# A change to a kernel

A Trainium2 kernel in raw Bass. Each change is traced through the code before it is run; then its result is given, and at the end why.

## The inputs

From the reference program:

~~~python
D_MODEL = 1024
BATCH = 1
SEQ = 1024
DEPTH = 1
SSD_EXPAND = 2
SSD_D_INNER = SSD_EXPAND * D_MODEL
SSD_HEAD_DIM = 64
SSD_N_HEADS = SSD_D_INNER // SSD_HEAD_DIM
SSD_N_GROUPS = 4
SSD_HEADS_PER_GROUP = SSD_N_HEADS // SSD_N_GROUPS
SSD_D_STATE = 128
SSD_CONV_WIDTH = 4
SSD_CHUNK = 128
SSD_CONV_DIM = SSD_D_INNER + 2 * SSD_N_GROUPS * SSD_D_STATE
ATTN_HEAD_DIM = 64
ATTN_N_HEADS = D_MODEL // ATTN_HEAD_DIM
ATTN_N_KV_HEADS = 4
ATTN_REP = ATTN_N_HEADS // ATTN_N_KV_HEADS
ATTN_WINDOW = 128
ATTN_WIDTH = ATTN_N_HEADS * ATTN_HEAD_DIM
KV_WIDTH = ATTN_N_KV_HEADS * ATTN_HEAD_DIM
ROPE_THETA = 10000.0
FFN_D_FF = 2816
FFN_CONV_WIDTH = 3
NORM_EPS = 1e-6
IN_SIZES = (SSD_D_INNER, SSD_CONV_DIM, SSD_N_HEADS, ATTN_WIDTH, KV_WIDTH, KV_WIDTH, D_MODEL, D_MODEL)
IN_PROJ_DIM = sum(IN_SIZES)
kernel_name = "hybrid_ssd_swa_sink_gated_convffn"
~~~

The reference program's inputs, by name, type and shape:

~~~text
x: float32 [1, 1024, 1024]
positions: int32 [1, 1024]
norm_mix_pre_w: float32 [1, 1024]
w_in: float32 [1, 1024, 8736]
ssd_conv_w: float32 [1, 4, 3072]
ssd_conv_b: float32 [1, 3072]
ssd_dt_bias: float32 [1, 32]
ssd_a_log: float32 [1, 32]
ssd_d: float32 [1, 32]
ssd_norm_w: float32 [1, 2048]
ssd_w_out: float32 [1, 2048, 1024]
attn_sinks: float32 [1, 16]
attn_w_out: float32 [1, 1024, 1024]
w_mix_out: float32 [1, 1024, 1024]
norm_mix_post_w: float32 [1, 1024]
norm_ffn_pre_w: float32 [1, 1024]
ffn_w_up: float32 [1, 1024, 5632]
ffn_conv_w: float32 [1, 3, 5632]
ffn_conv_b: float32 [1, 5632]
ffn_w_down: float32 [1, 2816, 1024]
norm_ffn_post_w: float32 [1, 1024]
~~~

## The kernel

This version passes the check below. Parts that the changes do not touch are left out, as marked.

~~~python
from contextlib import ExitStack
import concourse.bass as bass
from concourse import mybir
P = 128
SEQ = 1024
D = 1024
KT = D // P
NT = SEQ // P
HALF = 512
INNER = 2048
NH = 32
NG = 4
HPG = NH // NG
HD = 64
GW = HPG * HD
# ... lines 16 to 25 left out
FF = 2816
FT = FF // P
EPS = 1e-6
# ... lines 29 to 40 left out
AX = mybir.AxisListType.X
# ... lines 42 to 52 left out
def hybrid_block_kernel(nc, A, out):
# ... lines 54 to 64 left out
    with ExitStack() as whole:
        def hold(ctx, name, shape, dt=F32):
            return ctx.enter_context(nc.sbuf_tensor(name, shape, dt))
        ident = hold(whole, "ident", [P, P])
# ... lines 69 to 88 left out
class Stage:
# ... lines 90 to 98 left out
    def sb(self, name, shape, dt=F32):
        return self.ctx.enter_context(self.nc.sbuf_tensor(f"{self.tag}_{name}", shape, dt))
    def ps(self, name, shape):
        return self.ctx.enter_context(self.nc.psum_tensor(f"{self.tag}_{name}", shape, F32))
    def sem(self, name):
        self.used.append(self.nc.alloc_semaphore(name=f"{self.tag}_{name}"))
        return self.used[-1]
# ... lines 106 to 110 left out
    def __init__(self, eng, sem, base=0):
        self.eng, self.sem, self.n, self.base = eng, sem, 0, base
# ... lines 113 to 116 left out
    def wait(self, n=None):
        self.eng.wait_ge(self.sem, self.base + (self.n if n is None else n))
def matmul3(pe, dst, s_hi, s_lo, m_hi, m_lo, first, last):
    pe.matmul(dst, s_hi, m_hi, start=first, stop=False)
    pe.matmul(dst, s_hi, m_lo, start=False, stop=False)
    return pe.matmul(dst, s_lo, m_hi, start=False, stop=last)
# ... lines 123 to 131 left out
class Carry:
    def __init__(self, nc, ctx):
        def hold(name, shape, dt=F32):
            return ctx.enter_context(nc.sbuf_tensor(name, shape, dt))
# ... lines 136 to 143 left out
        self.ps = ctx.enter_context(nc.psum_tensor("ps_zg", [P, 2, HALF], F32))
# ... lines 145 to 147 left out
        at = 0
        def part(of, n, pattern, **sizes):
# ... lines 150 to 157 left out
        at = 0
# ... lines 159 to 170 left out
        def sem(name):
            self.used.append(nc.alloc_semaphore(name=f"carry_{name}"))
            return self.used[-1]
# ... lines 174 to 186 left out
def front(nc, A, rows_s, acs_s, feat_s, tok_s, ident, utri, band, ones, consts_done, u_hi, u_lo,
# ... lines 188 to 192 left out
    with Stage(nc, "fr") as s:
# ... lines 194 to 201 left out
        w_raw, w_hi, w_lo = carry.g_raw, carry.g_hi, carry.g_lo
        ps_a = s.ps("ps_a", [P, SEQ])
        ps = (ps_a[:], carry.ps[:].rearrange("p a n -> p (a n)"))
# ... lines 205 to 240 left out
        hi_done, lo_done, product_done, tap_done, conv_own, conv_done, silu_done, turned, t_out = (
# ... lines 242 to 353 left out
                def do(ins):
                    own.did(ins)
                    own.wait()
# ... lines 357 to 398 left out
        def _(act):
# ... lines 400 to 405 left out
            def root(t):
                act.wait_ge(v_ready, t + 1)
                own.did(act.activation(stat[:, t, 2:3], stat[:, t, 1:2], ACT.Ln))
                own.wait()
                act.activation(stat[:, t, 3:4], stat[:, t, 2:3], ACT.Exp, scale=-0.5).then_inc(r0_ready, 1)
            def split_rows(h):
# ... lines 412 to 415 left out
                act.activation(row_w(c, 0)[:, k:k + 4], carry.row_raw(h), ACT.Copy).then_inc(rw_hi_done, 1)
            def split_u(t):
                act.wait_ge(t_done, t + 1)
                act.activation(u_hi[:, :, t * P:(t + 1) * P], ps_t[:], ACT.Copy).then_inc(u_hi_done, 1)
            def split(i, j):
                f = 2 * i + j
                act.wait_ge(w_in[j], 16 * (i + 1))
                act.activation(w_hi[:, j], w_raw[:, j], ACT.Copy).then_inc(hi_done, 1)
# ... lines 424 to 437 left out
            def table_u():
                act.wait_ge(ins_in, 64)
                act.activation(a_neg[:], alog[:], ACT.Exp).then_inc(a_ready, 1)
                act.wait_ge(u_need, 1)
                act.activation(t3[:], t2[:], ACT.Exp).then_inc(u_ready, 1)
            def table_exps():
# ... lines 444 to 446 left out
                act.activation(cdecay[:], tot[:], ACT.Exp).then_inc(exps_done, 1)
            def table_sin():
                act.wait_ge(ang_ready, 1)
                act.activation(sin_t[:], ang[:], ACT.Sin)
                act.activation(cos_t[:], m_t[:], ACT.Sin, scale=-1.0, bias=half_pi[:]).then_inc(exps_done, 1)
# ... lines 452 to 490 left out
            act.activation(carry.g_hi[:, 0], carry.g_raw[:, 0], ACT.Copy).then_inc(carry.g_hi_done, 1)
# ... lines 492 to 494 left out
            for k in range(KT):
                q = k // 2
                act.wait_ge(carry.z_in[q % 2], 16 * (q // 2 + 1))
                act.activation(carry.z_hi[:, k], carry.z_raw(q)[:, k % 2], ACT.Copy).then_inc(carry.z_hi_done, 1)
            act.wait_ge(carry.seg_min, 1)
            act.activation(carry.a_row[:, 0], carry.a_row[:, 0], ACT.Exp).then_inc(carry.decays_done, 1)
        @block.vector
        def _(dve):
            own = Chain(dve, dve_own)
            def variance(t):
                dve.wait_ge(sq_done, t + 1)
                dve.tensor_scalar(stat[:, t, 1:2], stat[:, t, 0:1], 1.0 / D, EPS, ALU.mult, ALU.add).then_inc(v_ready, 1)
# ... lines 507 to 530 left out
            def split(i, j):
                f = 2 * i + j
                dve.wait_ge(hi_done, f + 1)
                dve.tensor_tensor(w_lo[:, j], w_raw[:, j], w_hi[:, j].bitcast(F32), ALU.subtract).then_inc(lo_done, 1)
# ... lines 535 to 545 left out
            def by_tokens(i, j, first):
# ... lines 547 to 550 left out
                dve.tensor_copy(xt[:, j], ps_t[:]).then_inc(t_out, 1)
            table = Chain(dve, table_own)
            def do(ins):
                table.did(ins)
                table.wait()
            def table_dt():
# ... lines 557 to 560 left out
                dve.scalar_tensor_tensor(t2[:], mx[:], -2.0, t1[:], ALU.mult, ALU.add).then_inc(u_need, 1)
# ... lines 562 to 662 left out
        def _(pe):
# ... lines 664 to 688 left out
            def turn(f, j, first):
# ... lines 690 to 692 left out
                else:
                    pe.wait_ge(t_out, f)
# ... lines 695 to 754 left out
def mixers(nc, A, rows_s, acs_s, feat_s, tok_s, gate_s, o_s, y_s, ident, utri, band, u_hi, u_lo,
           dt_v, acs, ea, decay, cdecay, cos_t, sin_t, carry):
    R2 = HD // 2
    with Stage(nc, "mx") as s:
# ... lines 759 to 768 left out
        kept = carry.raw[:, 0, 0:GW]
# ... lines 770 to 792 left out
        ps_d = s.ps("ps_d", [P, HALF])
        ps_e = s.ps("ps_e", [P, HALF])
        ps_f = s.ps("ps_f", [P, HALF])
# ... lines 796 to 819 left out
        def _(sp):
# ... lines 821 to 834 left out
            def load_z(g, q):
                place = carry.z_late[:, 2 * q - 4:2 * q - 2] if q >= 2 else carry.z_raw(q)
                sp.dma_start(place, A["w_z"][g, :, 2 * q:2 * q + 2]).then_inc(z_in[q % 2], 16)
# ... lines 838 to 880 left out
        def _(pool):
            def group(g, first, last):
                own = Chain(pool, pool_own, g * OWN)
                heads = slice(g * HPG, (g + 1) * HPG)
                def do(ins):
                    own.did(ins)
                    own.wait()
                def rotate(c):
# ... lines 889 to 898 left out
                    pool.tensor_tensor(qr[:, :, R2:HD], m1[:], m2[:], ALU.add).then_inc(rotated, 1)
# ... lines 900 to 904 left out
                for c in range(NT):
# ... lines 906 to 933 left out
                    pool.tensor_tensor(seg[:], (carry.a_row[:, 0] if opening else seg[:]),
                                       cbm[:].unsqueeze(1).to_broadcast([P, HPG, P]), ALU.mult).then_inc(mix_ready, 1)
# ... lines 936 to 952 left out
        def _(act):
            def split_o(k):
# ... lines 955 to 957 left out
                act.activation(carry.o_part(0, k), carry.o_raw[:, k], ACT.Copy).then_inc(o_hi_done, 1)
            def gate_tile(g, c, first):
# ... lines 960 to 963 left out
                act.activation(g_out[:, j], ps_g[:], ACT.Copy).then_inc(gate_out, 1)
                act.wait_ge(gate_out, n + 1)
                act.dma_start(gate_s[4 * g + c // 2, :, j * HALF:(j + 1) * HALF], g_out[:, j]).then_inc(g_stored[j], 16)
            def outputs(g, c, opening, then=()):
# ... lines 968 to 971 left out
                act.activation(y_t[:, j], ps_e[:].rearrange("p (a n) -> p a n", a=4), ACT.Copy).then_inc(y_out, 1)
# ... lines 973 to 975 left out
                act.activation(o_t[:, j], ps_f[:, 0:2 * P].rearrange("p (a n) -> p a n", a=2), ACT.Copy).then_inc(o_out, 1)
# ... lines 977 to 984 left out
            def split_z(g, k):
# ... lines 986 to 988 left out
                act.activation(z_hi[:, k], raw, ACT.Copy).then_inc(z_hi_done, 1)
            def split_gate(w, use):
                act.wait_ge(g_in[w], 16 * (use + 1))
                act.activation(g_hi[:, w], g_raw[:, w], ACT.Copy).then_inc(g_hi_done, 1)
            def group(g, first, last):
                for c in range(NT):
# ... lines 995 to 999 left out
                    act.activation(silu[:], ps_z[:], ACT.Exp, scale=-1.0).then_inc(z_exp_done, 1)
# ... lines 1001 to 1004 left out
                    act.activation(k_t[:, j], ps_a[:, 2 * P:3 * P], ACT.Copy).then_inc(q_ready, 1)
                    if not opening:
                        act.wait_ge(seg_min, n + 1)
                        act.activation(seg[:], seg[:], ACT.Exp).then_inc(decays_done, 1)
# ... lines 1009 to 1011 left out
                    act.activation(silu[:], silu[:], ACT.Ln, bias=one[:]).then_inc(z_ln_done, 1)
                    act.wait_ge(z_ln_done, n + 1)
                    act.activation(silu[:], silu[:], ACT.Exp, scale=-1.0).then_inc(z_sig_done, 1)
# ... lines 1015 to 1017 left out
                    if last and c == NT - 2:
                        act.wait_ge(g_in[1], 16 * (KT + 1))
                        act.activation(carry.out_hi[:], g_raw[:, 1], ACT.Copy).then_inc(out_w_hi_done, 1)
# ... lines 1021 to 1036 left out
                    act.activation(sink_e[:], mx[:, 1], ACT.Exp).then_inc(sink_done, 1)
# ... lines 1038 to 1053 left out
                    act.activation(p_t[:, :, 0:b], ps_s[:].rearrange("p a b (k n) -> p (a b) k n", n=P)[:, :, 0:b],
                                   ACT.Copy).then_inc(p_ready, 1)
# ... lines 1056 to 1058 left out
                    act.activation(stat[:, 2:3], stat[:, 1:2], ACT.Ln).then_inc(act_own, 1)
                    act.wait_ge(act_own, n + 1)
                    act.activation(stat[:, 3:4], stat[:, 2:3], ACT.Exp, scale=-0.5).then_inc(r0_ready, 1)
# ... lines 1062 to 1071 left out
        def _(dve):
# ... lines 1073 to 1082 left out
            def group(g, first, last):
                own = Chain(dve, dve_own, g * OWN)
                heads = bass.ds(g * HPG, HPG)
                def do(ins):
                    own.did(ins)
                    own.wait()
                for c in range(NT):
# ... lines 1090 to 1099 left out
                    dve.tensor_tensor(cbm[:], ps_d[:, 0:P], utri[:], ALU.mult).then_inc(cbm_ready, 1)
# ... lines 1101 to 1137 left out
                    if c == 0:
                        dve.wait_ge(state_done, (NT - 1) * g + 1)
                        dve.tensor_copy(state[:], ps_f[:]).then_inc(state_ready, 1)
                    elif c < NT - 1:
                        do(dve.tensor_tensor(heads_of(kept[:]), heads_of(state[:]), bcast(cdecay[:, c, heads], HD), ALU.mult))
                        dve.wait_ge(state_done, (NT - 1) * g + c + 1)
                        dve.tensor_tensor(state[:], kept[:], ps_f[:], ALU.add).then_inc(state_ready, 1)
# ... lines 1145 to 1156 left out
                    dve.tensor_tensor(xd[:], ps_d[:], xd[:], ALU.add).then_inc(y2_ready, 1)
# ... lines 1158 to 1166 left out
                    dve.tensor_scalar(stat[:, 1:2], stat[:, 0:1], 1.0 / GW, EPS, ALU.mult, ALU.add).then_inc(v_ready, 1)
# ... lines 1168 to 1183 left out
        def _(pe):
# ... lines 1185 to 1245 left out
            def group(g, first, last_group):
                for c in range(NT):
# ... lines 1248 to 1261 left out
                    pe.matmul(ps_d[:, 0:P], bc_f[:, j, 0], bc_f[:, j, 1], start=True, stop=True).then_inc(cb_done, 1)
# ... lines 1263 to 1279 left out
                    if c < NT - 1:
# ... lines 1281 to 1283 left out
                        pe.matmul(ps_f[:], b_tok[:, j], xdec[:], start=True, stop=True).then_inc(state_done, 1)
# ... lines 1285 to 1293 left out
                    for r in range(REP):
                        for b in range(keys // P):
                            last = pe.transpose(ps_s[:, r // 2, r % 2, b * P:(b + 1) * P], sc[:, r, b * P:(b + 1) * P], ident[:])
# ... lines 1297 to 1306 left out
def late(nc, A, gate_s, o_s, y_s, x2_s, ff_s, out, ident, carry):
    TAPS = 3
    BLK = ((0, 5), (5, 6), (11, 6), (17, 5))
    NBK = len(BLK)
    PB = 2 * NBK
    PAIRS = KT // 2
    TH = NT // 2
# ... lines 1314 to 1317 left out
    LAST = FT - 1
    with Stage(nc, "lt") as s:
        def at(name, kb, shape, dt=F32):
            return nc.alloc_sbuf_tensor_at(f"lt_{name}", shape, dt, offset=BASE + int(kb * 1024))
# ... lines 1322 to 1328 left out
        m_hi = [at(f"m_hi{k}", place[0], [P, D], F32R) for k, place in enumerate(m_places)]
        m_lo = [at(f"m_lo{k}", place[1], [P, D], F32R) for k, place in enumerate(m_places)]
        y_t = at("y_t", 144, [P, 3, D])
        sig = at("sig", 156, [P, 2, SEQ])
        post = at("post", 156, [P, D])
        pre = at("pre", 160, [P, D])
        merged = at("merged", 164, [P, KT, SEQ])
        x_t = merged[:, 0:2]
        w_raw = at("w_raw", 196, [P, 2, KT, P])
        w_raw2 = at("w_raw2", 148, [P, 2, KT, P])
        stat = at("stat", 204, [P, 2, NT, 6])
        cw = at("cw", 204.5, [P, FT, 2, TAPS + 1])
        ssq = at("ssq", 205.25, [P, 2, TH, KT])
        v, r0, tmp, r = (at(n, 204.375 + i / 32, [P, 2, TH]) for i, n in enumerate(("v", "r0", "tmp", "r")))
# ... lines 1343 to 1363 left out
        xc_a = at("xc_a", 164, [P, SEQ])
        fo = at("fo", 168, [P, SEQ])
        e_hi = at("e_hi", 172, [P, 4, HALF], F32R)
        e_lo = at("e_lo", 180, [P, 4, HALF], F32R)
        e_f = at("e_f", 180, [P, 4, HALF])
# ... lines 1369 to 1374 stand in the diff
        st_b = at("st_b", 188, [P, 4, HALF])
        st_1 = at("st_1", 80, [P, 4, HALF])
        st_u = at("st_u", 144, [P, 2, HALF])
        st_s = at("st_s", 108, [P, 2, HALF])
        st_r = at("st_r", 116, [P, 1, HALF])
        ps = s.ps("ps", [P, 3, D])
        ps_t = s.ps("ps_t", [P, KT, P])
        ps_f = ps_t[:].rearrange("p (j t) n -> p j t n", j=2)
        bank = [ps[:, n // 2, (n % 2) * HALF:(n % 2 + 1) * HALF] for n in range(6)]
        ps_p1, ps_p6, ps_p2, ps_p4, ps_p3, ps_p5 = bank
        ps_p7 = ps_t[:, 0:KT // 2].rearrange("p k n -> p (k n)")
        up_a, up_b = ps[:, 1], ps[:, 2]
        junk = ps[:, 1, 0:HALF]
# ... lines 1388 to 1403 left out
        c11_done, c12_done, c21_done, c22_done = (s.sem(n) for n in "c11_done c12_done c21_done c22_done".split())
        tap_a_done, tap_b_done, conv_a_own, conv_b_own, conv_a_done, conv_b_done, gelu_done, ff_done, ff_stored = (
            s.sem(n) for n in "tap_a_done tap_b_done conv_a_own conv_b_own conv_a_done conv_b_done gelu_done ff_done ff_stored".split())
        first_in, raw_in = s.sems("first_in", 2), s.sems("raw_in", 2)
        f_in, g_in = s.sems("f_in", 6), s.sems("g_in", 7)
# ... lines 1409 to 1414 stand in the diff
            s.sem(n) for n in "fsq_done fv_ready ln_done fr0_ready out_ready down_own".split())
        block = s.block()
        x_tiles = A["x"].rearrange("(t p) d -> t p d", p=P)
        out_tiles = out.rearrange("(t p) d -> t p d", p=P)
# ... lines 1419 to 1436 left out
        def merge_bank(n):
            return carry.ps[:].rearrange("p a n -> p (a n)") if n == 0 else ps[:, n % 2]
        def mix_slot(t):
            return (t + 2) % 3
        LO, HI = slice(0, KH), slice(KH, KT)
# ... lines 1442 to 1449 left out
        def raw(odd):
            tiles = w_raw if odd else w_raw2
# ... lines 1452 to 1460 left out
        def down_part(hi, k):
            if k < 4:
                ap = (e_lo, e_hi)[hi][:, k]
            elif k < 8:
                ap = a11[1 - hi][:, k - 4]
            elif k < 12:
                ap = s2[1 - hi][:, k - 8]
            elif k < 16:
                ap = s3[1 - hi][:, k - 12]
            elif k < 20:
                ap = a12[1 - hi][:, k - 16]
            else:
                ap = s4[1 - hi][:, k - 20]
            return ap.rearrange("p (a n) -> p a n", a=2)
        FIRST = ((0, e_f[:], 0), (4, h_f[:, 1, LO, 0:HALF], 1), (8, s2_f[:], 2), (12, h_f[:, 1, LO, HALF:SEQ], 3),
# ... lines 1476 to 1478 left out
        def group_of(groups, k):
            return max(n for n, g in enumerate(groups) if g[0] <= k)
# ... lines 1481 to 1488 left out
        def crossed(q):
            return q in (0, PAIRS - 1, PAIRS)
        def block_of(q, p):
            return (p // 2, p % 2) if crossed(q) else (p % NBK, p // NBK)
        def ends(q, j):
# ... lines 1494 to 1499 stand in the diff
            return prods[h][:, :, t * P:(t + 1) * P].rearrange("p (a b) c -> p a b c", a=2)
        def residual(h, t):
            return tokens_of(0, t) if h else row_tile(res[:, t])
        def row_tile(ap):
            return ap.rearrange("p (a b c) -> p a b c", a=2, b=4)
        @block.sync
        def _(sp):
            def load_merge(n):
                if n >= 4:
                    sp.wait_ge(w_lo_done, n - 3)
                sp.dma_start(w_raw[:, n % 2], merge_w(n)).then_inc(w_in[n % 2], 16)
# ... lines 1511 to 1535 left out
            def load_down(m):
                q, p = m // PB, m % PB
                b, j = block_of(q, p)
                k0, n = BLK[b]
# ... lines 1540 to 1544 left out
                sp.dma_start(w_raw[:, m % 2, 0:n], A["w_down"][2 * (q % PAIRS) + j, :, k0:k0 + n]).then_inc(dw_in[m % 2], 16)
# ... lines 1546 to 1554 left out
            for j in range(2):
                sp.wait_ge(w_lo_done, MERGE - 3 + j)
                sp.dma_start(w_raw[:, j], A["w_up"][j]).then_inc(first_in[j], 16)
# ... lines 1558 to 1582 left out
            sp.wait_ge(ff_done, FT)
            sp.dma_start(f_post[:], A["ffn_post_row"].partition_broadcast(P)).then_inc(post_in, 16)
            for m in range(8, 2 * PAIRS * PB):
                load_down(m)
            for t in range(TH):
                sp.wait_ge(out_ready, TH + t + 1)
                sp.dma_start(row_tile(out_tiles[TH + t]), tokens_of(1, t)).then_inc(late_stored, 16)
            sp.wait_ge(late_stored, 16 * TH)
        @block.gpsimd
        def _(pool):
            def sums(t):
                c = slice((t - TH) * P, (t - TH + 1) * P)
                pool.wait_ge(s3_ready, t - TH + 1)
                pool.wait_ge(s1_ready, t - TH + 1)
                pool.tensor_tensor(h0[:, LO, c], s1_f[:, :, c], h0[:, LO, c], ALU.subtract).then_inc(s2_ready, 1)
                pool.wait_ge(s2_ready, t - TH + 1)
# ... lines 1599 to 1633 left out
            for g in (0, 1, 2, 3, 5, 4):
                k, place, n = FIRST[g]
# ... lines 1636 to 1640 left out
                pool.dma_start(place, ff_s[k:k + place.shape[1], :, 0:HALF].rearrange("k p n -> p k n")).then_inc(f_in[g], 16)
            pool.wait_ge(product_done, N_PRODUCTS * LAST)
            pool.wait_ge(ff_done, FT)
            for g, (k, place) in enumerate(SECOND):
                pool.wait_ge(block_used, PB + 2 * g)
                pool.dma_start(place, ff_s[k:k + place.shape[1], :, HALF:SEQ].rearrange("k p n -> p k n")).then_inc(g_in[g], 16)
            for t in range(TH):
                pool.dma_start(res[:, t], x2_s[t]).then_inc(x2_in, 16)
            for t in range(TH):
                pool.wait_ge(out_ready, t + 1)
                pool.dma_start(row_tile(out_tiles[t]), tokens_of(0, t)).then_inc(out_stored, 16)
            pool.wait_ge(out_stored, 16 * TH)
            for t in range(TH):
                pool.dma_start(residual(1, t), row_tile(x2_s[TH + t])).then_inc(late_in, 16)
        @block.scalar
        def _(act):
            def rstd(t, n, src_ap, junk_ap):
                act.activation(junk_ap, src_ap, ACT.Square, accum_out=stat[:, n, t, 0:1]).then_inc(sq_done, 1)
                act.wait_ge(v_ready, 2 * t + n + 1)
                act.activation(stat[:, n, t, 2:3], stat[:, n, t, 1:2], ACT.Ln).then_inc(act_own, 1)
                act.wait_ge(act_own, 2 * t + n + 1)
                act.activation(stat[:, n, t, 3:4], stat[:, n, t, 2:3], ACT.Exp, scale=-0.5).then_inc(r0_ready, 1)
            def split_h(t):
                c = slice(t * P, (t + 1) * P)
                act.wait_ge(turned, t + 1)
                if t < TH:
                    act.activation(h0[:, :, c], ps_t[:], ACT.Copy).then_inc(h0_done, 1)
                    act.activation(h_hi[:, :, c], ps_t[:], ACT.Copy).then_inc(h_hi_done, 1)
                else:
                    act.activation(s1_f[:, :, (t - TH) * P:(t - TH + 1) * P], ps_t[:, HI], ACT.Copy).then_inc(a22_kept, 1)
                    act.activation(h_hi[:, HI, c], ps_t[:, HI], ACT.Copy).then_inc(h_hi_done, 1)
                    act.wait_ge(s3_ready, t - TH + 1)
                    act.activation(h_hi[:, LO, c], h_f[:, 1, LO, c], ACT.Copy).then_inc(s3_hi_done, 1)
            def split_op(n, i, odd, first):
# ... lines 1675 to 1681 left out
                act.activation(hi, src, ACT.Copy).then_inc(op_hi_done, 1)
            def keep_p1(i):
                act.wait_ge(c11_done, i)
                act.wait_ge(product_done, N_PRODUCTS * i - (N_PRODUCTS - 1))
                act.activation(p1[:], ps_p1, ACT.Copy).then_inc(p1_kept, 1)
            def tap_a(i, first):
# ... lines 1688 to 1690 left out
                act.activation(xc_a[:], up_a, ACT.Identity, scale=cw[:, bass.ds(i, 1), 1, TAPS - 1],
                               bias=cw[:, bass.ds(i, 1), 1, TAPS]).then_inc(tap_a_done, 1)
            def tap_b(i, first):
# ... lines 1694 to 1697 left out
                act.activation(xc_b[:], up_b, ACT.Identity, scale=cw[:, bass.ds(i, 1), 0, TAPS - 1],
# ... lines 1699 to 1710 left out
                tap_a(i, False)
                split_op(6, i + 1, next_odd, False)
            def split_down(m):
                n = BLK[block_of(m // PB, m % PB)[0]][1]
# ... lines 1715 to 1721 stand in the diff
                else:
                    act.wait_ge((g_in if h else f_in)[group_of(SECOND if h else FIRST, k)], 16)
# ... lines 1724 to 1733 stand in the diff
            def copy_out(q, j):
                f = 2 * q + j
                act.wait_ge(block_used, PB * q + ends(q, j))
                if f >= 2:
                    act.wait_ge(f_turned, f - 1)
# ... lines 1739 to 1749 stand in the diff
            def split_src(n):
                m = n - EARLY - RAW
                if m >= 0:
                    act.wait_ge(s_in[m % 3], 16 * (m // 3 + 1))
                act.activation(operand(n)[0], src_raw(n), ACT.Copy).then_inc(s_hi_done, 1)
# ... lines 1755 to 1757 left out
            def split_mix(k):
                act.wait_ge(m_in[k % 3], 16 * (k // 3 + 1))
                act.activation(m_hi[k][:], y_t[:, k % 3], ACT.Copy).then_inc(m_hi_done, 1)
            def split_merged(k):
                act.wait_ge(out_done, 2 * KT + k + 1)
                act.wait_ge(o_free, k + 1)
                act.activation(h_hi[:, k], merged[:, k], ACT.Copy).then_inc(c_hi_done, 1)
# ... lines 1765 to 1791 left out
            act.activation(a_hi[:], w_raw[:, 1], ACT.Copy).then_inc(first_hi_done, 1)
            act.wait_ge(first_in[0], 16)
            act.wait_ge(c_lo_done, KT)
            act.activation(b_hi[:], w_raw[:, 0], ACT.Copy).then_inc(first_hi_done, 1)
            for t in range(NT):
# ... lines 1797 to 1799 left out
                rstd(t, 0, ps[:, mix_slot(t)], y_t[:, t % 3])
# ... lines 1801 to 1805 left out
            act.activation(p1[:], ps_p2, ACT.Copy).then_inc(first_kept, 1)
            act.wait_ge(first_done, 3)
            act.activation(u2[:], ps_p3, ACT.Copy).then_inc(first_kept, 1)
            split_h(NT - 1)
            act.wait_ge(s2_ready, TH)
            act.activation(s2_hi[:], h0[:, LO], ACT.Copy).then_inc(sum_hi_done, 1)
# ... lines 1812 to 1814 left out
            act.activation(s1_hi[:], s1_f[:], ACT.Copy).then_inc(sum_hi_done, 1)
            for n in range(2, 4):
                split_op(n, 1, True, True)
            act.wait_ge(s4_ready, TH)
            act.activation(s4_hi[:], h0[:, HI], ACT.Copy).then_inc(sum_hi_done, 1)
# ... lines 1820 to 1855 left out
            for q in range(2 * PAIRS):
                for p in range(PB):
                    m = PB * q + p
                    if 6 <= m + 2 < 2 * PAIRS * PB:
                        split_down(m + 2)
                    if q == PAIRS - 1 and p % 2:
                        act.wait_ge(block_used, m + 1)
                        for k in range(BLK[p // 2][0], sum(BLK[p // 2])):
                            split_ff(1, k)
                    if q and p == 1:
                        squares(2 * q - 2) if crossed(q - 1) else None
                    if q and p == 3:
                        squares(2 * q - 1)
                        if q == PAIRS:
                            root(0)
                    if p == NBK + 2 and not crossed(q):
# ... lines 1872 to 1880 stand in the diff
            def do(ins):
                down.did(ins)
                down.wait()
            def rstd(t, n):
                dve.wait_ge(sq_done, 2 * t + n + 1)
                dve.tensor_scalar(stat[:, n, t, 1:2], stat[:, n, t, 0:1], 1.0 / D, EPS, ALU.mult, ALU.add).then_inc(v_ready, 1)
                dve.wait_ge(r0_ready, 2 * t + n + 1)
                newton(dve, own, stat[:, n, t, 3:4], stat[:, n, t, 1:2], stat[:, n, t, 4:5], stat[:, n, t, 5:6])
            def split_h(t):
                c = slice(t * P, (t + 1) * P)
                if t < TH:
# ... lines 1892 to 1894 left out
                n, e = t - TH + 1, slice((t - TH) * P, (t - TH + 1) * P)
                dve.wait_ge(turned, t + 1)
                if n == 1:
                    dve.wait_ge(h0_done, TH)
                dve.tensor_tensor(h_f[:, 1, LO, c], ps_t[:, LO], h0[:, LO, e], ALU.subtract).then_inc(s3_ready, 1)
                dve.wait_ge(a22_kept, n)
                dve.tensor_tensor(s1_f[:, :, e], ps_t[:, LO], s1_f[:, :, e], ALU.add).then_inc(s1_ready, 1)
# ... lines 1902 to 1912 left out
            def combine(i, product, dst, in_bank, other, sem):
                dve.wait_ge(product_done, N_PRODUCTS * i - (N_PRODUCTS - product))
                dve.tensor_tensor(dst, in_bank, other[:], ALU.add).then_inc(sem, 1)
# ... lines 1916 to 1933 left out
            def conv(i, j, xc, up, tap_done, conv_own, conv_done):
                dve.wait_ge(tap_done, i + 1)
                dve.scalar_tensor_tensor(xc[:, 1:SEQ], up[:, 0:SEQ - 1], cw[:, bass.ds(i, 1), j, 1],
                                         xc[:, 1:SEQ], ALU.mult, ALU.add).then_inc(conv_own, 1)
                dve.wait_ge(conv_own, i + 1)
                dve.scalar_tensor_tensor(xc[:, 2:SEQ], up[:, 0:SEQ - 2], cw[:, bass.ds(i, 1), j, 0],
                                         xc[:, 2:SEQ], ALU.mult, ALU.add).then_inc(conv_done, 1)
# ... lines 1941 to 1963 left out
                for n in range(4, 6):
                    split_op(n, i + 1, next_odd)
                conv_a(i)
                split_op(6, i + 1, next_odd)
# ... lines 1968 to 1996 stand in the diff
            def split_merge(n):
                dve.wait_ge(w_hi_done, n - 1)
                dve.tensor_tensor(w_lo[:, n % 2], w_raw[:, n % 2], w_hi[:, n % 2].bitcast(F32), ALU.subtract).then_inc(w_lo_done, 1)
            def split_src(n):
                hi, lo = operand(n)
# ... lines 2002 to 2009 left out
            def gate(n):
# ... lines 2011 to 2018 left out
                else:
                    dve.tensor_tensor(sig[:, j], sig[:, j], ps[:, j], ALU.mult).then_inc(scaled, 1)
                    dve.wait_ge(scaled, n - KT + 1)
                    dve.wait_ge(out_done, n - KT + 1)
                    dve.tensor_tensor(merged[:, f], merged[:, f], sig[:, j], ALU.add).then_inc(out_done, 1)
# ... lines 2024 to 2044 left out
            dve.tensor_tensor(a_lo[:], w_raw[:, 1], a_hi[:].bitcast(F32), ALU.subtract).then_inc(first_lo_done, 1)
            dve.wait_ge(first_hi_done, 2)
            dve.tensor_tensor(b_lo[:], w_raw[:, 0], b_hi[:].bitcast(F32), ALU.subtract).then_inc(first_lo_done, 1)
            dve.wait_ge(rows_in, 32)
            for t in range(NT):
                j, y = t % 2, y_t[:, t % 3]
                rstd(t, 0)
                dve.scalar_tensor_tensor(y, ps[:, mix_slot(t)], stat[:, 0, t, 5:6], post[:], ALU.mult, ALU.mult).then_inc(y_ready, 1)
                dve.wait_ge(y_ready, t + 1)
                dve.wait_ge(x_in[j], 16 * (t // 2 + 1))
                dve.tensor_tensor(x_t[:, j], x_t[:, j], y, ALU.add).then_inc(x2_ready, 1)
# ... lines 2056 to 2061 left out
            dve.tensor_tensor(ps_p2, ps_p4, p1[:], ALU.add).then_inc(c11_done, 1)
# ... lines 2063 to 2065 left out
            dve.tensor_tensor(ps_p3, ps_p5, u2[:], ALU.add).then_inc(c12_done, 1)
# ... lines 2067 to 2069 left out
            dve.tensor_tensor(ps_p4, ps_p1, p1[:], ALU.add).then_inc(c21_done, 1)
            for n in range(2):
                split_op(n, 1, True)
            dve.wait_ge(s2_ready, TH)
# ... lines 2074 to 2076 left out
            dve.tensor_tensor(ps_p5, ps_p6, u2[:], ALU.add).then_inc(c22_done, 1)
# ... lines 2078 to 2120 left out
            for q in range(2 * PAIRS):
                for p in range(PB):
                    m = PB * q + p
                    if 6 <= m + 2 < 2 * PAIRS * PB:
                        split_down(m + 2)
                    if q == PAIRS - 1 and p % 2:
                        for k in range(BLK[p // 2][0], sum(BLK[p // 2])):
                            split_ff(1, k)
                    if q and p == 1 and crossed(q - 1):
                        to_tokens(2 * q - 2)
                    if q and p == 3:
                        to_tokens(2 * q - 1)
                        if q == PAIRS:
                            down_rstd(0)
                            dve.wait_ge(x2_in, 16 * TH)
                    if p == NBK + 2 and not crossed(q):
# ... lines 2137 to 2148 stand in the diff
                pe.wait_ge(h_ready, t + 1)
                if t:
                    pe.wait_ge(h_lo_done, t)
                    pe.wait_ge(h0_done, min(t, TH))
                for k in range(KT):
                    last = pe.transpose(ps_t[:, k], y_t[:, t % 3, k * P:(k + 1) * P], ident[:])
                last.then_inc(turned, 1)
            def mix(t, k):
                for h in range(2):
                    last = matmul3(pe, ps[:, mix_slot(t), h * HALF:(h + 1) * HALF], h_hi[:, k, t * P:(t + 1) * P],
# ... lines 2159 to 2167 left out
            def pair(i, second):
# ... lines 2169 to 2184 left out
                if second:
                    pe.wait_ge(s1_ready, TH)
# ... lines 2187 to 2196 left out
                    pe.wait_ge(sum_lo_done, 3)
                product(ps_p3, b22, s4, True, True).then_inc(product_done, 1)
                op(5)
                pe.wait_ge(conv_a_done, i)
# ... lines 2201 to 2206 stand in the diff
                    pe.wait_ge(t_out, f - 1)
                    pe.wait_ge(fsq_done, f - 1)
                for t in range(TH):
                    last = pe.transpose(ps_f[:, f % 2, t], d_f[:, f % 2, t * P:(t + 1) * P], ident[:])
                last.then_inc(f_turned, 1)
# ... lines 2212 to 2265 left out
            pe.wait_ge(h_lo_done, TH)
# ... lines 2267 to 2277 left out
            pe.wait_ge(s3_lo_done, TH)
# ... lines 2279 to 2282 left out
            with pe.Fori(2, FT) as i:
                pair(i, False)
            for q in range(2 * PAIRS):
# ... lines 2286 to 2288 left out
                if q == 1:
                    pe.wait_ge(conv_b_done, FT)
                if q >= 2:
                    pe.wait_ge(f_out, 2 * q - 2)
                for p in range(PB):
                    m = PB * q + p
                    b, j = block_of(q, p)
                    pe.wait_ge(dw_lo_done, m + 1)
                    for k in range(BLK[b][0], sum(BLK[b])):
# ... lines 2298 to 2313 stand in the diff
    import numpy as np
    def tiles(w, width):
        k, n = w.shape
        return np.ascontiguousarray(w.reshape(k // P, P, n // width, width).transpose(2, 1, 0, 3))
    def columns(*rows):
# ... lines 2319 to 2322 left out
    w_up = ffn_w_up[0].reshape(D, 2, FT, P).transpose(0, 2, 1, 3).reshape(D, 2 * FF)
    conv = [r.reshape(2, FT, P) for r in (*ffn_conv_w[0], ffn_conv_b[0])]
    head_order = [(h % 2) * 2 + h // 2 for h in range(REP)]
    freq = (10000.0 ** (-np.arange(HD // 2, dtype=np.float32) * 2.0 / HD)).astype(np.float32)
    return {
# ... lines 2328 to 2343 left out
        "w_mix": np.ascontiguousarray(w_mix_out[0].reshape(KT, P, D).transpose(1, 0, 2)),
# ... lines 2345 to 2351 left out
def kernel(**inputs):
# ... lines 2353 to 2360 left out
    out = nc.dram_tensor("out", (SEQ, D), F32, kind="ExternalOutput").ap()
    hybrid_block_kernel(nc, aps, out)
    got = run_bass_kernel_spmd(nc, [arrays], core_ids=[0])
    return got.results[0]["out"].reshape(1, SEQ, D)
~~~

## The check

Each version is built for the chip and then run in the instruction-level simulator with its race detector on. The run must end, and the outputs must be finite and agree with the reference within bounds. A version can fail by a data race, a semaphore race, a deadlock, NaN or inf, wrong values, a read of memory that it has not written, or a refusal by the build. The simulator fills memory that was never written with NaN and refuses most reads of bytes that still belong to an earlier tile. The race detector takes semaphore waits and drains, with what follows from them, as order. Queue order serves between TensorE's matmuls and transposes, except in the row-tile case below; on another engine it does not order a compute instruction's write after an earlier compute instruction's read, whatever the distance. It also counts as data races, when nothing orders them, two engines on one PSUM bank and 32-partition quadrant, reads included; two matmuls from different row tiles of one tiling mode into one bank and quadrant; and two Pool instructions in which different Q7 cores both read or both write the same 16 partitions, the cores being counted from each operand's start partition. A wait on an engine's compute instruction covers its earlier compute instructions. Most reads of SBUF or PSUM bytes last written under another tensor's name are refused, padding included.

## Change 1, to the kernel above

~~~diff
--- before.py
+++ after.py
@@ -1369,6 +1369,7 @@
         d_hi = at("d_hi", 148, [P, 2, KT, P], F32R)
         d_lo = at("d_lo", 136, [P, 2, KT, P], F32R)
         d_f = at("d_f", 156, [P, 2, HALF])
+        d_kept = [(at(f"k{n}_hi", kb, [P, KT, P], F32R), at(f"k{n}_lo", kb + 4, [P, KT, P], F32R)) for n, kb in enumerate((80, 188))]
         f_post = at("f_post", 160, [P, D])
         res = at("res", 120, [P, TH, D])
         prods = at("prod0", 64, [P, KT, HALF]), at("prod1", 120, [P, KT, HALF])
@@ -1409,6 +1410,7 @@
         dw_in, dw_hi_done, dw_lo_done = s.sems("dw_in", 2), s.sem("dw_hi_done"), s.sem("dw_lo_done")
         post_in, x2_in, late_in, out_stored, late_stored = (
             s.sem(n) for n in "post_in x2_in late_in out_stored late_stored".split())
+        last_done = s.sem("last_done")
         block_used, f_hi_done, f_lo_done, f_out, f_turned, t_out = (
             s.sem(n) for n in "block_used f_hi_done f_lo_done f_out f_turned t_out".split())
         fsq_done, fv_ready, ln_done, fr0_ready, out_ready, down_own = (
@@ -1494,6 +1496,13 @@
             return PB if j else (PB - 1 if crossed(q) else NBK)
         def ps_d(q, j):
             return ps[:, 2 if q % 2 else 0, j * HALF:(j + 1) * HALF]
+        def down_w(m):
+            kept = m - (2 * PAIRS * PB - NBK)
+            if 0 <= kept < 2:
+                return d_kept[kept][0][:], d_kept[kept][1][:]
+            return d_hi[:, m % 2], d_lo[:, m % 2]
+        def last_bank(part):
+            return ps[:, 0 if part else 2, 0 if part else HALF:HALF // 2 if part else HALF + HALF // 2]
         def by_features(h, f):
             return prods[h][:, f]
         def tokens_of(h, t):
@@ -1715,7 +1724,7 @@
                 if m >= 2:
                     act.wait_ge(block_used, m - 1)
                 act.wait_ge(dw_in[m % 2], 16 * (m // 2 + 1))
-                act.activation(d_hi[:, m % 2, 0:n], w_raw[:, m % 2, 0:n], ACT.Copy).then_inc(dw_hi_done, 1)
+                act.activation(down_w(m)[0][:, 0:n], w_raw[:, m % 2, 0:n], ACT.Copy).then_inc(dw_hi_done, 1)
             def split_ff(h, k):
                 if k == LAST:
                     act.wait_ge(ff_done, FT)
@@ -1724,10 +1733,10 @@
                 if k == LAST and not h:
                     act.wait_ge(product_done, N_PRODUCTS * (LAST - 1) + 5)
                 act.activation(down_part(True, k), ff_of(h, k), ACT.Copy).then_inc(f_hi_done, 1)
-            def squares(f):
-                h, j = f // KT, f % 2
-                act.wait_ge(t_out, f + 1)
-                for t in range(TH):
+            def squares(f, ts=range(TH), part=0):
+                h, j = f // KT, (f + part) % 2
+                act.wait_ge(t_out, f + part + 1)
+                for t in ts:
                     ins = act.activation(junk[:, t * P:(t + 1) * P], ps_f[:, j, t], ACT.Square,
                                          accum_out=ssq[:, h, t, f % KT:f % KT + 1])
                 ins.then_inc(fsq_done, 1)
@@ -1739,11 +1748,19 @@
                 else:
                     act.wait_ge(ff_done, FT)
                 act.activation(d_f[:, j], ps_d(q, j), ACT.Copy).then_inc(f_out, 1)
-            def root(h):
-                act.wait_ge(fv_ready, h + 1)
-                act.activation(tmp[:, h], v[:, h], ACT.Ln).then_inc(ln_done, 1)
-                act.wait_ge(ln_done, h + 1)
-                act.activation(r0[:, h], tmp[:, h], ACT.Exp, scale=-0.5).then_inc(fr0_ready, 1)
+            def root(h, ts=slice(0, TH), part=0):
+                act.wait_ge(fv_ready, h + part + 1)
+                act.activation(tmp[:, h, ts], v[:, h, ts], ACT.Ln).then_inc(ln_done, 1)
+                act.wait_ge(ln_done, h + part + 1)
+                act.activation(r0[:, h, ts], tmp[:, h, ts], ACT.Exp, scale=-0.5).then_inc(fr0_ready, 1)
+            def last_tile(part):
+                f, c = 2 * KT - 1, slice(part * HALF // 2, (part + 1) * HALF // 2)
+                act.wait_ge(last_done, part + 1)
+                if not part:
+                    act.wait_ge(f_turned, f - 1)
+                act.activation(d_f[:, 1, c], last_bank(part), ACT.Copy).then_inc(f_out, 1)
+                squares(f, range(2 * part, 2 * part + 2), part)
+                root(1, slice(2 * part, 2 * part + 2), part)
             def split_merge(n):
                 act.wait_ge(w_in[n % 2], 16 * (n // 2))
                 act.activation(w_hi[:, n % 2], w_raw[:, n % 2], ACT.Copy).then_inc(w_hi_done, 1)
@@ -1872,9 +1889,10 @@
                         squares(2 * q)
                     if p + 1 == ends(q, 0):
                         copy_out(q, 0)
-                copy_out(q, 1)
-            squares(2 * KT - 1)
-            root(1)
+                if q < 2 * PAIRS - 1:
+                    copy_out(q, 1)
+            for part in range(2):
+                last_tile(part)
         @block.vector
         def _(dve):
             own, down = Chain(dve, dve_own), Chain(dve, down_own)
@@ -1968,29 +1986,30 @@
             def split_down(m):
                 n = BLK[block_of(m // PB, m % PB)[0]][1]
                 dve.wait_ge(dw_hi_done, m + 1)
-                dve.tensor_tensor(d_lo[:, m % 2, 0:n], w_raw[:, m % 2, 0:n], d_hi[:, m % 2, 0:n].bitcast(F32),
+                dve.tensor_tensor(down_w(m)[1][:, 0:n], w_raw[:, m % 2, 0:n], down_w(m)[0][:, 0:n].bitcast(F32),
                                   ALU.subtract).then_inc(dw_lo_done, 1)
             def split_ff(h, k):
                 dve.wait_ge(f_hi_done, h * FT + k + 1)
                 dve.tensor_tensor(down_part(False, k), ff_of(h, k), down_part(True, k).bitcast(F32),
                                   ALU.subtract).then_inc(f_lo_done, 1)
-            def to_tokens(f):
-                h, j = f // KT, f % 2
-                dve.wait_ge(f_turned, f + 1)
+            def to_tokens(f, ts=slice(0, TH), part=0):
+                h, j = f // KT, (f + part) % 2
+                dve.wait_ge(f_turned, f + part + 1)
                 if h:
                     dve.wait_ge(out_ready, TH)
-                place = by_features(h, f % KT).rearrange("p (t c) -> p t c", c=P)
-                dve.tensor_tensor(place, ps_f[:, j], f_post[:, (f % KT) * P:(f % KT + 1) * P].unsqueeze(1).to_broadcast([P, TH, P]),
+                place = by_features(h, f % KT).rearrange("p (t c) -> p t c", c=P)[:, ts]
+                dve.tensor_tensor(place, ps_f[:, j, ts],
+                                  f_post[:, (f % KT) * P:(f % KT + 1) * P].unsqueeze(1).to_broadcast([P, ts.stop - ts.start, P]),
                                   ALU.mult).then_inc(t_out, 1)
-            def down_rstd(h):
-                dve.wait_ge(fsq_done, KT * (h + 1))
-                do(dve.tensor_reduce(v[:, h], ssq[:, h], AX, ALU.add))
-                dve.tensor_scalar(v[:, h], v[:, h], 1.0 / D, EPS, ALU.mult, ALU.add).then_inc(fv_ready, 1)
-                dve.wait_ge(fr0_ready, h + 1)
-                do(dve.tensor_tensor(tmp[:, h], r0[:, h], r0[:, h], ALU.mult))
-                do(dve.tensor_tensor(tmp[:, h], tmp[:, h], v[:, h], ALU.mult))
-                do(dve.tensor_scalar(tmp[:, h], tmp[:, h], -0.5, 1.5, ALU.mult, ALU.add))
-                do(dve.tensor_tensor(r[:, h], r0[:, h], tmp[:, h], ALU.mult))
+            def down_rstd(h, ts=slice(0, TH), part=0):
+                dve.wait_ge(fsq_done, KT * (h + 1) + part)
+                do(dve.tensor_reduce(v[:, h, ts], ssq[:, h, ts], AX, ALU.add))
+                dve.tensor_scalar(v[:, h, ts], v[:, h, ts], 1.0 / D, EPS, ALU.mult, ALU.add).then_inc(fv_ready, 1)
+                dve.wait_ge(fr0_ready, h + part + 1)
+                do(dve.tensor_tensor(tmp[:, h, ts], r0[:, h, ts], r0[:, h, ts], ALU.mult))
+                do(dve.tensor_tensor(tmp[:, h, ts], tmp[:, h, ts], v[:, h, ts], ALU.mult))
+                do(dve.tensor_scalar(tmp[:, h, ts], tmp[:, h, ts], -0.5, 1.5, ALU.mult, ALU.add))
+                do(dve.tensor_tensor(r[:, h, ts], r0[:, h, ts], tmp[:, h, ts], ALU.mult))
             def output(h, t):
                 dve.scalar_tensor_tensor(tokens_of(h, t), tokens_of(h, t), r[:, h, t:t + 1], residual(h, t), ALU.mult,
                                          ALU.add).then_inc(out_ready, 1)
@@ -2137,12 +2156,14 @@
                         to_tokens(2 * q)
                     if q == PAIRS and p >= NBK:
                         output(0, p - NBK)
-            to_tokens(2 * KT - 1)
-            down_rstd(1)
             dve.wait_ge(late_in, 16 * TH)
-            for t in range(TH):
-                dve.wait_ge(t_out, 2 * KT)
-                output(1, t)
+            for part in range(2):
+                ts = slice(2 * part, 2 * part + 2)
+                to_tokens(2 * KT - 1, ts, part)
+                down_rstd(1, ts, part)
+                for t in range(2 * part, 2 * part + 2):
+                    dve.wait_ge(t_out, 2 * KT + part)
+                    output(1, t)
         @block.tensor
         def _(pe):
             def turn(t):
@@ -2201,6 +2222,18 @@
                 product(ps_p2, b21, a12, True, True).then_inc(product_done, 1)
                 op(6)
                 product(ps_p4, t4, a22, True, True).then_inc(product_done, 1)
+            def last_product(m, n, k, part):
+                w_h, w_l = down_w(m)
+                return matmul3(pe, last_bank(part), w_h[:, n], w_l[:, n],
+                               down_part(True, k)[:, part], down_part(False, k)[:, part], k == 0, k == FT - 1)
+            def turn_last(part):
+                f = 2 * KT - 1
+                pe.wait_ge(f_out, f + part + 1)
+                pe.wait_ge(t_out, f + part - 1)
+                pe.wait_ge(fsq_done, f + part - 1)
+                for t in range(2 * part, 2 * part + 2):
+                    last = pe.transpose(ps_f[:, 1 - part, t], d_f[:, 1, t * P:(t + 1) * P], ident[:])
+                last.then_inc(f_turned, 1)
             def turn_down(f):
                 pe.wait_ge(f_out, f + 1)
                 if f >= 2:
@@ -2298,16 +2331,27 @@
                         if q % PAIRS == 0 and j == 0:
                             pe.wait_ge(f_lo_done, FT * (q // PAIRS) + k + 1)
                         n = k - BLK[b][0]
-                        last = matmul3(pe, ps_d(q, j).rearrange("p (a n) -> p a n", a=2), d_hi[:, m % 2, n], d_lo[:, m % 2, n],
-                                       down_part(True, k), down_part(False, k), k == 0, k == FT - 1)
-                    last.then_inc(block_used, 1)
+                        w_h, w_l = down_w(m)
+                        if 2 * q + j == 2 * KT - 1:
+                            last = last_product(m, n, k, 0)
+                        else:
+                            last = matmul3(pe, ps_d(q, j).rearrange("p (a n) -> p a n", a=2), w_h[:, n], w_l[:, n],
+                                           down_part(True, k), down_part(False, k), k == 0, k == FT - 1)
+                    last.then_inc(last_done if m == 2 * PAIRS * PB - 1 else block_used, 1)
                     if q and p == 0 and crossed(q - 1):
                         turn_down(2 * q - 2)
                     if q and p == 2:
                         turn_down(2 * q - 1)
                     if p == NBK + 1 and not crossed(q):
                         turn_down(2 * q)
-            turn_down(2 * KT - 1)
+            for b in range(NBK):
+                m = 2 * PAIRS * PB - NBK + b
+                for n in range(BLK[b][1]):
+                    last = last_product(m, n, BLK[b][0] + n, 1)
+                if b == 1:
+                    turn_last(0)
+            last.then_inc(last_done, 1)
+            turn_last(1)
 def lay_out(x, positions, norm_mix_pre_w, w_in, ssd_conv_w, ssd_conv_b, ssd_dt_bias, ssd_a_log, ssd_d,
             ssd_norm_w, ssd_w_out, attn_sinks, attn_w_out, w_mix_out, norm_mix_post_w,
             norm_ffn_pre_w, ffn_w_up, ffn_conv_w, ffn_conv_b, ffn_w_down, norm_ffn_post_w):
~~~

### Trace

1. Hunks in order.
- `d_kept`: two F32R hi/lo pairs, `[P, KT, P]`, at 80/84 KiB and 188/192 KiB.
- New semaphore `last_done`.
- `down_w(m)` picks `d_kept` or `d_hi`/`d_lo`; `last_bank(part)` picks two PSUM half banks.
- ScalarE: `split_down` writes through `down_w`; `squares` and `root` take `ts`, `part`; new `last_tile`; final `copy_out(7, 1)`, `squares(15)`, `root(1)` replaced.
- - VectorE: `split_down` writes through `down_w`; `to_tokens`, `down_rstd` take parts; the tail runs twice, with the `late_in` wait moved ahead.
- TensorE: `last_product`, `turn_last`; the m = 63 increment moves to `last_done`; a second pass over four blocks follows the loop.

2. Indices. PAIRS = 4, PB = 8, NBK = 4, so m runs 0..63. At q = 7, `crossed` is false, so p = 4..7 is j = 1 with b = 0..3, m = 60..63. In `down_w`, kept = m - 60: m = 60 and 61 use `d_kept`, m = 62 uses `d_hi[:, 0]`, m = 63 `d_hi[:, 1]`. No later `split_down` exists, so all four blocks survive to the second pass. Blocks hold 5, 6, 6, 5 rows; `0:n` is written and only `n` in that range is read, under the same names. Those bytes need no initial fill.

3. Are 80..88 and 188..196 KiB free by m = 60? Each member is 8*128*4 = 4 KiB. Printed overlaps are `st_1` (80..88), `st_b` (188..196) and `merged` (164..196). prod0 ends at 80, `e_lo` at 188, and `w_raw` starts at 196. The addresses of `a11`, `s2`, `s3`, `a12`, `s4` and the `SECOND` list are left out. If `st_1` and `st_b` are staging for the second half, as their names and the seven `g_in` semaphores suggest, they are filled after `block_used` reaches at least 8, while first-half operands are live, so they cannot lie on operands; `split_ff(1, k)` empties them in q = 3. What is printed shows no overlap.

4. Is the write into those bytes ordered after VectorE's read of the staging? ScalarE's `split_down(60)` does `act.wait_ge(block_used, m - 1)`, 59, a TensorE count. At q = 4, TensorE waited on `f_lo_done` up to 44, which VectorE raises after its staging reads. VectorE's own lo write follows `dw_hi_done` 61, which covers ScalarE's earlier reads. Ordered through semaphores rather than queue order.

5. Who loses an increment on `block_used`? It now ends at 63. Waits in the last trips: `split_down(63)` needs 62; `copy_out(7, 0)` needs 56 + 4 = 60. The one wait for 64 was `copy_out(7, 1)`, now skipped by `if q < 2 * PAIRS - 1`. The waits in `load_down` are left out, but SP issues all loads up to m = 63 and m = 63 itself must precede that block's use, so a wait there for 64 could not have passed before. Slot reuse also holds: m = 62 writes `d_hi[:, 0]` after 61, with m = 58 its previous occupant.

6. PSUM banks. `ps` gives each middle index two banks. `last_bank(0)` is `ps[:, 2, 512:768]`, bank 5; `last_bank(1)` is `ps[:, 0, 0:256]`, bank 0. Could bank 0 still be read by ScalarE from q = 6, j = 0? That is f = 12; `turn_down(12)` at q = 6, p = 5 waits `f_out` 13, raised by that copy. Bank 5 last held f = 11, covered at q = 7 by `pe.wait_ge(f_out, 2 * q - 2)` = 12. Meanwhile `last_tile(0)` reads bank 5 after `last_done` 1 while TensorE writes bank 0 and `ps_t`; `junk` is bank 2. No shared bank.

7. Is accumulation right? Each part starts at k == 0 and stops at 21, in its own bank. The Trainium skill's PSUM page says a first matmul clears its bank's written bits across the quadrants written; bank 0 and bank 5 are separate, and the interleaved transposes of `turn_last(0)` go to `ps_f[:, 1]`, a third bank. The part 1 group is therefore not disturbed. Moving operand `down_part(True, k)[:, part]` is `[P, 256]`, output `[P, 256]`, tokens 256*part onward, matching `d_f[:, 1, c]`, with c 0:256 then 256:512.

8. `d_f[:, 1]` earlier fed the f = 13 transposes. `last_tile(0)` waits `f_turned` 14, which that turn raises; part 1's half follows the same wait. `f_out` is 15 after f = 14, then 16 and 17; `turn_last` wants f + part + 1 = 16, 17.

9. `ps_f` slots. `1 - part` gives 1 then 0; the readers use `(15 + part) % 2`, also 1 then 0. Slot 1 last held f = 13: `turn_last(0)` waits `t_out` 14 and `fsq_done` 14. Slot 0 held f = 14: waits 15 and 15. `to_tokens` wants `f_turned` 16 and 17, which the two turns raise. `squares` wants `t_out` 16, 17. Each slot is one bank of 512 fp32, and ScalarE reads it after VectorE through `t_out`. Bank sharing in time does not arise.

10. Statistics. `fsq_done` reaches 15 at f = 14, then 16, 17; `down_rstd(1, ts, part)` waits 16 + part. `ssq[:, 1, 0:2]` is complete at 16, including column 7 for t = 0, 1. `fv_ready`, `ln_done`, `fr0_ready`: 1 for h = 0, then 2, 3, and `h + part + 1` asks for the same. Slices of `v`, `tmp`, `r0`, `r` are disjoint between parts. The `do` chain waits on each own result before the next read; `v` is reread only after `fr0_ready`, which follows `fv_ready`.

11. Can the engines wait in a circle? TensorE finishes m = 63 (`last_done` 1); ScalarE copies (`f_out` 16); TensorE, after b = 1 of the second pass, turns (`f_turned` 16); VectorE gives `t_out` 16; ScalarE squares; VectorE gives `fv_ready` 2; ScalarE gives `fr0_ready` 2; VectorE writes outputs 0, 1. Beyond the `f_out` 16 wait of that turn, TensorE does not wait for any of this: it finishes and raises `last_done` 2 on the last matmul (`last` in `turn_last` is local). ScalarE then enters part 1, and the same chain ends with 17s. VectorE's moved `late_in` wait depends on `out_stored`, thus on `out_ready` 4 from q = 4. It closes without needing the tail.

12. Outputs. `output(1, t)` after `t_out` 16 reads all eight features of t = 0, 1; part 1 writes `place[:, 2:4]` while SP stores tokens 0, 1, so bytes are disjoint. `out_ready` still rises in t order to 8. The broadcast shape `[P, 2, P]` equals both other operands. Only one PSUM tensor input is used, legal for VectorE. TensorE's second pass needs no new weight wait, since `dw_lo_done` 61..64 was met in the main loop.

13. Weighing: no fault was found. The riskiest new access is ScalarE's write of `d_kept`, since operand addresses are unseen; its order is closed by `act.wait_ge(block_used, m - 1)`. Next is bank 0 reuse, closed by the `f_out` 13 wait in `turn_down(12)`. Forecast: the version should pass.

Verdict before the run: it passes the check (chance of passing: 85 in 100).

### Result

The version passed the check.

## Why change 1 passed

A near version failed with a data race:

~~~text
PsumBankConflict: PSUM bank conflict (core 0): Activation READ(lt_ps) and the earlier PE WRITE(lt_ps) both use PSUM bank 5, partitions 0-31, and nothing orders them: the earlier instruction is PE instruction #9336 and engine Activation is only synchronized with PE instructions through #9316.
Prior Instruction I-16513 :  PE Matmult out=[dt.float32@lt_ps_set+2816:[[3072, 128], [1, 256]]] in=[dt.float32r@lt_h_lo_10437_set+2304:[[8192, 128], [1, 256]], dt.float32r@lt_k1_hi_10504_set+128:[[1024, 128], [1, 128]]] start_tensor_calc=False stop_tensor_calc=False tile_size=(128, 128) tile_position=(0, 0) 
[cut]
~~~

From that version to this one (the hunks that bear on the fault; 3 others are left out):

~~~diff
--- before.py
+++ after.py
@@ -1502,4 +1502,6 @@
                 return d_kept[kept][0][:], d_kept[kept][1][:]
             return d_hi[:, m % 2], d_lo[:, m % 2]
+        def last_bank(part):
+            return ps[:, 0 if part else 2, 0 if part else HALF:HALF // 2 if part else HALF + HALF // 2]
         def by_features(h, f):
             return prods[h][:, f]
@@ -1757,5 +1759,5 @@
                 if not part:
                     act.wait_ge(f_turned, f - 1)
-                act.activation(d_f[:, 1, c], ps_d(2 * PAIRS - 1, 1)[:, c], ACT.Copy).then_inc(f_out, 1)
+                act.activation(d_f[:, 1, c], last_bank(part), ACT.Copy).then_inc(f_out, 1)
                 squares(f, range(2 * part, 2 * part + 2), part)
                 root(1, slice(2 * part, 2 * part + 2), part)
@@ -2223,11 +2225,13 @@
             def last_product(m, n, k, part):
                 w_h, w_l = down_w(m)
-                return matmul3(pe, ps_d(2 * PAIRS - 1, 1)[:, part * HALF // 2:(part + 1) * HALF // 2], w_h[:, n], w_l[:, n],
+                return matmul3(pe, last_bank(part), w_h[:, n], w_l[:, n],
                                down_part(True, k)[:, part], down_part(False, k)[:, part], k == 0, k == FT - 1)
             def turn_last(part):
                 f = 2 * KT - 1
                 pe.wait_ge(f_out, f + part + 1)
+                pe.wait_ge(t_out, f + part - 1)
+                pe.wait_ge(fsq_done, f + part - 1)
                 for t in range(2 * part, 2 * part + 2):
-                    last = pe.transpose(ps_f[:, 1, t], d_f[:, 1, t * P:(t + 1) * P], ident[:])
+                    last = pe.transpose(ps_f[:, 1 - part, t], d_f[:, 1, t * P:(t + 1) * P], ident[:])
                 last.then_inc(f_turned, 1)
             def turn_down(f):
~~~

The easiest break lay in PSUM. TensorE begins part 1's products right after `last_done` reaches 1, and ScalarE's `last_tile(0)` starts copying part 0 on that same count; nothing orders the two. They must therefore use different banks. `last_bank` ensures it: part 0 is `ps[:, 2, 512:768]`, bank 5, and part 1 is `ps[:, 0, 0:256]`, bank 0.

The near version kept both halves in `ps_d(2 * PAIRS - 1, 1)`, which is bank 5. Its message shows a matmul writing at offset 2816 (2048 + 768, part 1's half) with weights `lt_k1_hi` at +128, that is m = 61, n = 1, still in the second pass. The ScalarE read is likely the part 0 copy in `last_tile(0)`; the printed text is cut before naming it.

The rule is in the message and in the Trainium skill's PSUM page: two engines may not touch one bank and 32-partition quadrant unordered, even at disjoint columns. That page measured TensorE writes against ScalarE reads raising an error on trn2, with wrong data for the reader. The near version on a chip: not run.

The trace in hindsight. The forecast was right. Step 6 decided it: it puts part 0 in bank 5 and part 1 in bank 0, and notes ScalarE reading the one "while TensorE writes bank 0". Recounted, f = 12 leaves bank 0 through the `f_out` 13 wait, and f = 11 leaves bank 5 through the `f_out` 12 wait. Step 3 rested on left-out addresses and the guess that `st_1` and `st_b` are second-half staging; the result settles that doubt for the simulator only. Step 5's claim about `load_down` also leaned on left-out lines. Step 13 ranked `d_kept` above the bank split, whereas the near version's run broke on the bank.

To carry over. When a last accumulation is split so that one engine evacuates the first half while TensorE computes the second, compute the PSUM bank of each half: disjoint columns of one bank still conflict unless a wait orders them.
